# A change to a kernel

A Trainium2 kernel in Tile. Each change is traced through the code before it is run; then its result is given, and at the end why.

## The inputs

From the reference program:

~~~python
D_MODEL = 1024
BATCH = 1
SEQ = 512
DEPTH = 1
DEC_BATCH = 8
DEC_SEQ = 4
PAST_LEN = 4096
PAGE_SIZE = 128
D_RNN = D_MODEL
N_LRU_BLOCKS = 8
LRU_BLOCK = D_RNN // N_LRU_BLOCKS
CONV_LRU = 4
LRU_C = 8.0
N_HEADS = 8
N_KV = 2
HEAD_DIM = D_MODEL // N_HEADS
WINDOW = 128
N_BUCKETS = 32
MAX_EXACT = N_BUCKETS // 2
MAX_DISTANCE = 128
D_FF = 4 * D_MODEL
CONV_FF = 3
EPS = 1e-6
Q_COLS = N_HEADS * HEAD_DIM
KV_COLS = N_KV * HEAD_DIM
IN_COLS = D_RNN + Q_COLS + 2 * KV_COLS + 2 * D_MODEL
kernel_name = "hawk_swa_sink_convffn_step"
_drawn_inputs = setup_inputs
def setup_inputs(seed: int = 0) -> dict:
    key = jax.random.key(seed)
    ks = jax.random.split(key, 32)
    nrm = lambda k, shape, s: s * jax.random.normal(k, shape, jnp.float32)
    u = jax.random.uniform(ks[20], (DEPTH, D_RNN), jnp.float32, 0.9, 0.999)
    sa = u ** (1.0 / LRU_C)
    return {
        "x_prompt": nrm(ks[0], (BATCH, SEQ, D_MODEL), 1.0),
        "x_sample": nrm(ks[1], (DEC_BATCH, DEC_SEQ, D_MODEL), 1.0),
        "state_lru_h": nrm(ks[2], (DEPTH, DEC_BATCH, D_RNN), 0.5),
        "state_lru_conv": nrm(ks[3], (DEPTH, DEC_BATCH, CONV_LRU - 1, D_RNN), 1.0),
        "cache_win_k": nrm(ks[4], (DEPTH, DEC_BATCH, WINDOW, N_KV, HEAD_DIM), 1.0),
        "cache_win_v": nrm(ks[5], (DEPTH, DEC_BATCH, WINDOW, N_KV, HEAD_DIM), 1.0),
        "state_ffn_conv": nrm(ks[6], (DEPTH, DEC_BATCH, CONV_FF - 1, 2 * D_FF), 1.0),
        "norm_mix_pre": 1.0 + nrm(ks[7], (DEPTH, D_MODEL), 0.05),
        "norm_mix_post": 1.0 + nrm(ks[8], (DEPTH, D_MODEL), 0.05),
        "norm_ffn_pre": 1.0 + nrm(ks[9], (DEPTH, D_MODEL), 0.05),
        "norm_ffn_post": 1.0 + nrm(ks[10], (DEPTH, D_MODEL), 0.05),
        "w_in": nrm(ks[11], (DEPTH, D_MODEL, IN_COLS), D_MODEL ** -0.5),
        "conv_lru_w": nrm(ks[12], (DEPTH, CONV_LRU, D_RNN), CONV_LRU ** -0.5),
        "conv_lru_b": nrm(ks[13], (DEPTH, D_RNN), 0.01),
        "lru_wr": nrm(ks[14], (DEPTH, N_LRU_BLOCKS, LRU_BLOCK, LRU_BLOCK), LRU_BLOCK ** -0.5),
        "lru_br": nrm(ks[15], (DEPTH, D_RNN), 0.1),
        "lru_wi": nrm(ks[16], (DEPTH, N_LRU_BLOCKS, LRU_BLOCK, LRU_BLOCK), LRU_BLOCK ** -0.5),
        "lru_bi": nrm(ks[17], (DEPTH, D_RNN), 0.1),
        "lru_lambda": jnp.log(sa) - jnp.log1p(-sa),
        "w_lru_o": nrm(ks[18], (DEPTH, D_RNN, D_MODEL), D_RNN ** -0.5),
        "w_attn_o": nrm(ks[19], (DEPTH, Q_COLS, D_MODEL), Q_COLS ** -0.5),
        "w_out": nrm(ks[21], (DEPTH, D_MODEL, D_MODEL), D_MODEL ** -0.5),
        "attn_sink": nrm(ks[22], (DEPTH, N_HEADS), 1.0),
        "rel_bias": nrm(ks[23], (N_BUCKETS, N_HEADS), 0.5),
        "w_up": nrm(ks[24], (DEPTH, D_MODEL, 2 * D_FF), D_MODEL ** -0.5),
        "ffn_conv_w": nrm(ks[25], (DEPTH, CONV_FF, 2 * D_FF), CONV_FF ** -0.5),
        "ffn_conv_b": nrm(ks[26], (DEPTH, 2 * D_FF), 0.01),
        "w_down": nrm(ks[27], (DEPTH, D_FF, D_MODEL), D_FF ** -0.5),
    }
def setup_inputs(seed=0):
    import zlib
    import numpy as np
    out = dict(_drawn_inputs(seed))
    spreads = {}
    factors = {'ffn_conv_b': 6.958}
    for name, (base, spread) in spreads.items():
        noise = np.random.default_rng([zlib.crc32(name.encode()), seed]).standard_normal(out[name].shape)
        drawn = base * np.exp(spread * noise) if base else spread * noise
        out[name] = __import__('jax').numpy.asarray(drawn.astype(out[name].dtype))
    for name, factor in factors.items():
        out[name] = (out[name] * factor).astype(out[name].dtype)
    return out
~~~

## The kernel

This version passes the check below. Parts that the changes do not touch are left out, as marked.

~~~python
import math
from contextlib import ExitStack
import numpy as np
import concourse.bass as bass
import concourse.tile as tile
from concourse import mybir
from concourse.masks import make_identity
from concourse._compat import with_exitstack
F32 = mybir.dt.float32
F32R = mybir.dt.float32r
AF = mybir.ActivationFunctionType
ALU = mybir.AluOpType
AX = mybir.AxisListType
P = 128
D = 1024
KD = D // P
SEQ = 512
DB = 8
DT = 4
NS = DB * DT
NT = SEQ + NS
HALF = ((0, 256), (256, NT))
HALF2 = ((0, 272), (272, NT))
HN = 272
BP = SEQ - HN
NH = 8
NKV = 2
HD = 128
WIN = 128
NBK = 32
# ... lines 31 to 36 left out
SKEY = 2 * WIN + NKV * NS
# ... lines 38 to 59 left out
FB = (1.0,)
LASTS = 4
HELD = 5
TY = 1
TX = 4
DNS = 5
LAST_PLACES = {29: ('p3', 'p1', 'a22'), 30: ('p3', 'p1', 'a22'), 31: ('p1', 'a22')}
FIRST = 5
# ... lines 68 to 74 stand in the diff
def _bucket(d):
    n = np.maximum(d, 0)
    nf = np.maximum(n, 1).astype(np.float32)
    large = 16 + (np.log(nf / np.float32(16)) / np.float32(math.log(8.0)) * np.float32(16)).astype(np.int32)
    return np.where(n < 16, n, np.minimum(large, NBK - 1))
def _shape_constants():
    t = np.arange(WIN)
    ohp = np.zeros((NBK, WIN), np.float32)
    ohp[_bucket(WIN - 1 - t), t] = 1.0
    ohs = np.zeros((DT, NBK, SKEY), np.float32)
    msk = np.full((2, DB // 2, NH, DT, SKEY), NEG, np.float32)
    for tq in range(DT):
        for kv in range(NKV):
            hs = slice(4 * kv, 4 * kv + 4)
            for j in range(WIN):
                dd = tq + WIN - j
                if 0 <= dd < WIN:
                    ohs[tq, _bucket(np.array(dd)), kv * WIN + j] = 1.0
                    msk[:, :, hs, tq, kv * WIN + j] = 0.0
            for b in range(DB):
                for tk in range(DT):
                    dd = tq - tk
                    if 0 <= dd < WIN:
                        col = 2 * WIN + kv * NS + b * DT + tk
                        ohs[tq, _bucket(np.array(dd)), col] = 1.0
                        msk[b // 4, b % 4, hs, tq, col] = 0.0
    hsel = np.zeros((NH, DB // 2, NH, DT), np.float32)
    for h in range(NH):
        hsel[h, :, h, :] = 1.0
    return {
        "c_ohp": ohp,
        "c_ohs": ohs.reshape(DT * NBK, SKEY),
        "c_msk": msk.reshape(2, P, SKEY),
        "c_hsel": hsel.reshape(NH, P),
    }
@with_exitstack
def hawk_step(ctx, tc, I, O):
    nc = tc.nc
    act, dve, pool, pe = nc.scalar, nc.vector, nc.gpsimd, nc.tensor
    keep = ctx.enter_context(tc.tile_pool(name="const", bufs=1))
# ... lines 115 to 117 left out
    rp = ctx.enter_context(tc.tile_pool(name="raw", bufs=RAW_BUFS))
# ... lines 119 to 124 left out
    cp = mixer.enter_context(tc.tile_pool(name="mixer_const", bufs=1))
    mixer.enter_context(tc.manual_schedule(engines={act.engine, dve.engine, pool.engine}))
    def S(name, dt=F32):
        return sp.tile([P, SLOT], dt, tag="s", name=name)
    def T(name, dt=F32):
        return tp.tile([P, FLAT + 4], dt, tag="t", name=name)
    def RAW(name):
        return rp.tile([P, D], F32, tag="raw", name=name)
    def PM(name):
        return psm.tile([P, 512], F32, tag="mm", name=name)
    def PX(name):
        return psx.tile([P, 512], F32, tag="aux", name=name)
    def SM(name, shape, tag="sm"):
        return smp.tile(shape, F32, tag=tag, name=name)
    def f32(ap):
        return ap.bitcast(F32)
    def mm(out, l, r, start, stop):
        pe.matmul(out, l, r, start=start, stop=stop)
    def sub(out, a, b):
        dve.tensor_tensor(out=out, in0=a, in1=b, op=ALU.subtract)
    def mul(out, a, b):
        dve.tensor_tensor(out=out, in0=a, in1=b, op=ALU.mult)
    def add(out, a, b):
# ... lines 148 to 154 stand in the diff
    def sides():
        for e in sorted((e for e in side if e[0] <= now[0]), key=lambda e: e[:2]):
            try:
                e[0] = now[0] + (next(e[2]) or 1)
            except StopIteration:
                side.remove(e)
    def tick(target=0, dt=1):
        now[0] += dt
# ... lines 163 to 171 stand in the diff
            f()
        last.clear()
# ... lines 174 to 183 stand in the diff
    def wsrc(key):
        kind = key[0]
        if kind in ("wr", "wi"):
            return I["lru_" + kind][0, 4 * key[1]:4 * key[1] + 4].rearrange("n c d -> c n d")
        w = {"in": w_in, "lo": I["w_lru_o"][0], "ao": I["w_attn_o"][0], "out": I["w_out"][0]}[kind]
        c = key[-1]
        return w[:, c * P:(c + 1) * P].rearrange("(k p) n -> p k n", p=P)
    qkv_order = (16, 18, 8, 9, 10, 11, 17, 19, 12, 13, 14, 15)
    order = [("in", c) for c in qkv_order]
    order += [("in", c) for c in range(8)]
    order += [("in", 28 + c) for c in range(5)] + [("wg", 0)] + [("in", 28 + c) for c in range(5, 8)]
    order += [("ao", c) for c in range(8)] + [("wg", 1)]
    order += [("in", 20 + c) for c in range(8)]
    order += [("lo", c) for c in range(8)]
    order += [("out", c) for c in range(8)]
    wpos = {k: i for i, k in enumerate(order)}
    in_slots = {("out", c) for c in range(3, 8)} | {("in", c) for c in qkv_order[3:FIRST]}
    wraw, wunits, wnext = {}, {}, [0]
    def wname(i):
        return "_".join(str(z) for z in order[i])
    def wload(i):
        key = order[i]
        raw = wraw[i] = rp.tile([P, KD, P], F32, tag="raw", name="raw_" + wname(i))
        if key[0] == "wg":
            for z, nme in enumerate(("lru_wr", "lru_wi")):
                nc.sync.dma_start(out=raw[:, 4 * z:4 * z + 4, :],
                                  in_=I[nme][0, 4 * key[1]:4 * key[1] + 4].rearrange("n c d -> c n d"))
        else:
            nc.sync.dma_start(out=raw, in_=wsrc(key))
    def wclaim(target):
        target = min(target, 2 * len(order))
        for i in range(len(wraw), min(len(order), (target + 1) // 2 + 2)):
            if target:
                wload(i)
# ... lines 218 to 224 stand in the diff
            if order[i] in in_slots:
                t_ = S(f"w{x}{u}_{wname(i)}", F32R)[:, 0:512]
                t_ = t_.rearrange("p (k n) -> p k n", k=4)
            else:
# ... lines 229 to 235 stand in the diff
        (eng or dve).tensor_tensor(out=hl[1], in0=raw, in1=f32(hl[0]), op=ALU.subtract)
    def upto(key, a, look):
        return 2 * (wpos[key] + look) + a + 1
    class Full:
        def __init__(self, name, half=HALF):
            self.name, self.half, self.t = name, half, {}
        def alloc(self, k):
            new = S if k or self.name not in APART else (lambda nm, dt: cp.tile([P, SLOT], dt, name=nm))
            self.t[k] = (new(f"{self.name}H{k}", F32R), new(f"{self.name}L{k}", F32R))
            return self.t[k]
        def get(self, k, a, j):
            lo, hi = self.half[a]
            return self.t[k][j][:, lo:hi]
    class Pairs:
        half = HALF2
        def __init__(self, name):
            self.name, self.t = name, {}
        def get(self, k, a, j):
# ... lines 254 to 259 stand in the diff
            wh, wl = (wunits[2 * wpos[key] + k // 4][j][:, k % 4, :] for j in range(2))
            xh, xl = X.get(k, a, 0), X.get(k, a, 1)
            mm(ps[:, :n], wh, xh, k == 0, False)
            mm(ps[:, :n], wh, xl, False, False)
            mm(ps[:, :n], wl, xh, False, k == KD - 1)
    def step(key, X, a, done, target=None, look=2, quick=False):
        first_ = key == order[0] and a == 0
        ps = first_ps if first_ else PM("pm" + "_".join(str(z) for z in key) + f"_{a}")
        if first_:
            pass
        elif quick:
            mmhalf(ps, key, X, a, range(4))
            now[0] += 0.5
# ... lines 273 to 282 stand in the diff
    TOK = [(i * P, P, xp[i * P:(i + 1) * P, :]) for i in range(4)] + [(SEQ, NS, xs)]
    rows_a = cp.tile([32, P], F32, name="rows_a")
    act.dma_start(out=rows_a[0:8, :], in_=I["norm_mix_pre"].rearrange("o (k p) -> (o k) p", p=P))
    warm = keep.tile([P, 1], F32, name="warm")
    act.activation(warm, epst, AF.Sqrt)
    xt = {}
    def xload(i, halves=(0, 1)):
        t0, n, src = TOK[i]
        for z in halves:
            xt[i, z] = S(f"x{i}_{z}")
            nc.sync.dma_start(out=xt[i, z][:n, 0:512], in_=src[:, 512 * z:512 * z + 512])
    raw0 = wraw[0] = rp.tile([P, KD, P], F32, tag="raw", name="raw_" + wname(0))
    for z in range(2):
        xload(0, (z,))
# ... lines 297 to 310 stand in the diff
        nc.sync.dma_start(out=rows_a[r:r + 8, :], in_=I[nme].rearrange("o (k p) -> (o k) p", p=P))
    pv = keep.tile([P, 96], F32, name="pv")
# ... lines 313 to 319 stand in the diff
    for z in range(KEEP):
        dummy(z)
    G_PRE, G_POST, G_FPRE, G_FPOST, C_W, C_B, C_BR, C_BI, C_LAM = 0, 8, 16, 24, 32, 64, 72, 80, 88
    def newton_rstd(r, v, s_, sq):
        act.activation(s_, sq, AF.Sqrt, scale=1.0 / D, bias=epst)
        dve.tensor_scalar(v, sq, 1.0 / D, EPS, ALU.mult, ALU.add)
        dve.reciprocal(r, s_)
        mul(s_, r, r)
        stt(s_, s_, -0.5, v, ALU.mult, ALU.mult)
        stt(r, s_, 1.5, r, ALU.add, ALU.mult)
    h = Full("h")
    for k in range(KD):
        h.alloc(k)
    ss = cp.tile([P, 4, 5], F32, name="ss")
    dve.memset(ss, 1.0)
    def xsquare(i, z, on_act):
        n = TOK[i][1]
        j_, x_, o_ = T(f"jk{i}_{z}")[:n, 0:512], xt[i, z][:n, 0:512], ss[:n, z, i:i + 1]
        if on_act:
            act.activation(j_, x_, AF.Square, accum_out=o_)
        else:
            dve.scalar_tensor_tensor(out=j_, in0=x_, scalar=1.0, in1=x_, op0=ALU.mult, op1=ALU.mult, accum_out=o_)
    def xsquares(i):
        xsquare(i, 0, True)
        xsquare(i, 1, False)
# ... lines 345 to 351 left out
    def hsplit(k, a, ps):
        g = pv[:, G_PRE + k:G_PRE + k + 1]
        act.activation(h.get(k, a, 0), ps, AF.Copy, scale=g)
        stt(h.get(k, a, 1), ps, g, f32(h.get(k, a, 0)), ALU.mult, ALU.subtract)
    xsquare(0, 0, True)
    xsquare(1, 0, False)
    act.copy(pv[:, 0:8], ps0[:, 0:8])
    u0, u1 = wclaim(2)
    first_ps = PM("pm_first")
    def first_mm(k, i0, i1, start=False, stop=False):
        mm(first_ps[:, :256], wunits[k // 4][i0][:, k % 4, :], h.get(k, 0, i1), start, stop)
    ps_ta = []
    def turn_a(z):
        for kk in (2 * z, 2 * z + 1):
# ... lines 366 to 388 stand in the diff
    def keep_a(k):
        act.copy(xn[k][:, 0:256], ps_ta[k // 2][:, k % 2 * 256:k % 2 * 256 + 256])
    def keep_b(k, ps):
        (dve.tensor_copy if k % 4 > 1 else act.copy)(xn[k][:, 256:NT], ps[:, :288])
    def put_away():
# ... lines 394 to 400 stand in the diff
            ps = PX(f"ps_tb{k}")
            for i in (2, 3, 4):
                t0, n, _ = TOK[i]
                pe.transpose(ps[:, t0 - 256:t0 - 256 + n], xtile(i, k), ident[:n, :n])
# ... lines 405 to 410 stand in the diff
        spans = [(TOK[i][0] - t0, TOK[i][1], i) for i in range(i0, i1)]
        n = spans[-1][0] + spans[-1][1]
        last.append(lambda: xrstd(i0, i1))
        for o, w, i in spans:
# ... lines 415 to 425 stand in the diff
        last.extend(lambda k=k: keep_a(k) for k in range(6))
        yield
        turn_b(range(4))
        last.extend(lambda k=k: keep_a(k) for k in (6, 7))
        yield
        turn_b(range(4, KD))
        last.extend(lambda i=i: xsquares(i) for i in (3, 4))
        yield
        yield from roots(2, 5)
        dve.tensor_scalar(rq, ss[:, 1, 0:4], SCALE, None, ALU.mult)
    rows_b = cp.tile([64, P], F32, name="rows_b")
    nc.sync.dma_start(out=rows_b[0:32, :], in_=I["conv_lru_w"].rearrange("o t (k p) -> (o t k) p", p=P))
    for r, nme in ((32, "conv_lru_b"), (40, "lru_br"), (48, "lru_bi"), (56, "lru_lambda")):
        nc.sync.dma_start(out=rows_b[r:r + 8, :], in_=I[nme].rearrange("o (k p) -> (o k) p", p=P))
    fv = keep.tile([P, 256], F32, name="fv")
    rows_f = cp.tile([P, 2, P], F32, name="rows_f")
    fw = I["ffn_conv_w"].rearrange("o t (k p) -> (o t k) p", p=P)
    nc.sync.dma_start(out=rows_f[:, 0, :], in_=fw[0:128, :])
    nc.sync.dma_start(out=rows_f[0:64, 1, :], in_=fw[128:192, :])
    nc.sync.dma_start(out=rows_f[64:128, 1, :], in_=I["ffn_conv_b"].rearrange("o (k p) -> (o k) p", p=P))
    cc = cp.tile([P, 8], F32, name="cc")
    cneg = cp.tile([P, 8], F32, name="cneg")
    la = cp.tile([P, 8], F32, name="la")
    lz = cp.tile([P, 8], F32, name="lz")
    lz2 = cp.tile([P, 8], F32, name="lz2")
    st_rows = [S(f"st_rows{z}") for z in range(2)]
    for z, t_ in enumerate(st_rows):
        zs = slice(512 * z, 512 * z + 512)
        nc.sync.dma_start(out=t_[0:24, 0:512], in_=I["state_lru_conv"][0, :, :, zs].rearrange("b i d -> (b i) d"))
        nc.sync.dma_start(out=t_[24:32, 0:512], in_=I["state_lru_h"][0, :, zs])
    stT = cp.tile([P, KD, 32], F32, name="stT")
    def params():
        ps = PX("ps_rows")
        pe.transpose(ps[:, 0:32], rows_a[:, :], ident[:32, :32])
        pe.transpose(ps[:, 32:96], rows_b[:, :], ident[:64, :64])
        pe.transpose(ps[:, 128:256], rows_f[:, 0, :], ident)
        pe.transpose(ps[:, 256:384], rows_f[:, 1, :], ident)
        px = PX("ps_st")
        for k in range(KD):
            pe.transpose(px[:, k * 32:(k + 1) * 32], st_rows[k // 4][:32, (k % 4) * P:(k % 4 + 1) * P], ident[:32, :32])
# ... lines 466 to 468 left out
        dve.tensor_copy(stT, px[:, 0:256].rearrange("p (k r) -> p k r", k=KD))
# ... lines 470 to 472 left out
        act.activation(la, la, AF.Exp, scale=-1.0)
# ... lines 474 to 476 left out
        pmul = lambda o, x, y: pool.tensor_tensor(out=o, in0=x, in1=y, op=ALU.mult)
        pmul(lz, lz, la)
        pmul(lz2, lz, lz)
        pool.tensor_scalar(cc, lz2, 1.0 / 17.0, 1.0 / 15.0, ALU.mult, ALU.add)
# ... lines 481 to 484 left out
        pool.tensor_scalar(la, lam, -1.0, 0.0, ALU.mult, ALU.max)
        pool.tensor_scalar(cc, cc, 2.0, None, ALU.mult)
        pool.tensor_tensor(out=cc, in0=cc, in1=la, op=ALU.add)
        pool.tensor_scalar(cneg, cc, -8.0, None, ALU.mult)
        pool.tensor_scalar(cc, cc, 8.0, None, ALU.mult)
        yield
    sinkb = cp.tile([P, NH], F32, name="sinkb")
    nc.sync.dma_start(out=sinkb, in_=I["attn_sink"].partition_broadcast(P))
    sink8 = cp.tile([NH, 1], F32, name="sink8")
    nc.sync.dma_start(out=sink8, in_=I["attn_sink"].rearrange("o h -> h o"))
    hsel = cp.tile([NH, P], F32, name="hsel")
    nc.sync.dma_start(out=hsel, in_=I["c_hsel"])
    sinkr = cp.tile([P, 1], F32, name="sinkr")
    lt = cp.tile([P, DB // 2, NH, DT], F32, name="lt")
    pool.memset(lt, 0.0)
    rel4 = cp.tile([P, NH], F32, name="rel4")
    for t in range(DT):
        nc.sync.dma_start(out=rel4[32 * t:32 * t + 32, :], in_=I["rel_bias"])
    biasS = cp.tile([P, 2, SKEY], F32, name="biasS")
# ... lines 504 to 517 stand in the diff
            for b in range(DB // 2):
                pool.tensor_copy(lt[32 * t:32 * t + 32, b, :, t], rel4[32 * t:32 * t + 32, :])
        ohs = T("ohs")[:, 0:SKEY]
        nc.sync.dma_start(out=ohs, in_=I["c_ohs"])
        mk = []
        for g in range(2):
            m_ = T(f"mk{g}")[:, 0:SKEY]
            nc.sync.dma_start(out=m_, in_=I["c_msk"][g])
            mk.append(m_)
        yield 2
        ps = PX("ps_bs")
        mm(ps[:, 0:SKEY], lt.rearrange("p b h t -> p (b h t)"), ohs, True, True)
        mm(ps[:, 384:385], hsel, sink8, True, True)
# ... lines 531 to 535 left out
    def load_rep(hp):
        r = rscr[2 * hp:2 * hp + 2, :]
        pool.dma_start(out=rrep[hp], in_=bass.AP(r.tensor, r.offset, [[3 * WIN, 2], [0, P], [1, 3 * WIN]]))
    def load_btab(hp):
        bt = S(f"btab{hp}")[:, 0:512].rearrange("p (h j) -> p h j", h=2)
        src = rrep[hp][:, :, :]
        a = bass.AP(src.tensor, src.offset + WIN - 1, [[3 * WIN - 1, P], [3 * WIN * P, 2], [1, 2 * WIN]])
        pool.dma_start(out=bt, in_=a)
        btab[hp] = bt
    def cache_shift():
        for src, dst in (("cache_win_k", "s_win_k"), ("cache_win_v", "s_win_v")):
            act.dma_start(out=O[dst][0, :, 0:WIN - DT, :, :].rearrange("b j k d -> b (j k d)"),
                           in_=I[src][0, :, DT:WIN, :, :].rearrange("b j k d -> b (j k d)"))
        yield
    qs = cp.tile([P, DB, NH, DT], F32, name="qs")
    kn = cp.tile([P, NKV, NS], F32, name="kn")
    vn = cp.tile([P, NKV, NS], F32, name="vn")
    Q, K, V, A = Full("q"), Full("k"), Full("v"), Full("a")
    def split_ps(X, k, a, ps, extra=()):
        n = HALF[a][1] - HALF[a][0]
        act.activation(X.get(k, a, 0), ps[:, :n], AF.Copy)
        for dst, src in extra:
            act.copy(dst, src)
        sub(X.get(k, a, 1), ps[:, :n], f32(X.get(k, a, 0)))
    def scaled(dst, ps, a):
        lo, hi = HALF[a]
        mul(dst, ps[:, :hi - lo], rep[:, lo:hi])
# ... lines 563 to 568 left out
    def k_out(kv, kt):
        px = PX(f"pk{kv}")
        pe.transpose(px[:, 0:P], kt, ident)
# ... lines 572 to 576 left out
    def k_done(kv, a, ps):
        t = T(f"ks{kv}_{a}")
        scaled(t[:, 0:HALF[a][1] - HALF[a][0]], ps, a)
        if a == 0:
            K.alloc(kv)
            last.append(lambda: split_ps(K, kv, a, t))
        else:
            kt = SM(f"klast{kv}", [P, P])
            last.append(lambda: split_ps(K, kv, a, t, [(kn[:, kv, :], t[:, 256:288]), (kt, t[:, 128:256])]))
            start_at(now[0] + 2, k_out(kv, kt))
    vtmp = {}
    def v_tok(kv, v):
        px = PX(f"pv{kv}")
        for n in range(4):
            pe.transpose(px[:, n * P:(n + 1) * P], v[:, n * P:(n + 1) * P], ident)
        yield
        vh, vl = V.alloc(kv)
        act.activation(vh[:, 0:512], px, AF.Copy)
# ... lines 595 to 599 left out
    def v_done(kv, a, ps):
        lo, hi = HALF[a]
        if a == 0:
            vtmp[kv] = T(f"v{kv}")
        v = vtmp[kv]
        scaled(v[:, lo:hi], ps, a)
        if a == 1:
            act.copy(vn[:, kv, :], v[:, SEQ:NT])
            start_at(now[0] + 1, v_tok(kv, v))
    def softmax_a(s3, nh, sink, nm):
        st = SM("st_" + nm, [P, 6, 2], "st")
        mx, ng, sm, dn, ex = (st[:, z, :nh] for z in range(5))
        dve.tensor_reduce(mx, s3, AX.X, ALU.max)
        dve.tensor_tensor(out=mx, in0=mx, in1=sink, op=ALU.max)
        dve.tensor_scalar(ng, mx, -1.0, None, ALU.mult)
        sub(dn, sink, mx)
        for j in range(nh):
            act.activation(s3[:, j, :], s3[:, j, :], AF.Exp, bias=ng[:, j:j + 1], accum_out=sm[:, j:j + 1])
        act.activation(ex, dn, AF.Exp)
        return sm, ex
    def softmax_b(s3, nh, sm, ex):
# ... lines 621 to 627 stand in the diff
            mul(qs[:, :, hd, :], qs[:, :, hd, :], r)
        yield
    pvps = {}
    def attn_unit(hp, n):
        kv, np_ = hp // 2, n // 2
        nk = 1 if n == 0 else 2
        w = nk * P
        k0 = (n + 1) * P - w
        kh, kl = (K.t[kv][j][:, k0:k0 + w] for j in range(2))
        ps = PX(f"psc{hp}_{n}")
        for j in range(2):
            qh, ql = (Q.t[2 * hp + j][z][:, n * P:(n + 1) * P] for z in range(2))
            o = ps[:, j * w:(j + 1) * w]
            mm(o, qh, kh, True, False)
            mm(o, ql, kh, False, False)
            mm(o, qh, kl, False, True)
        yield
        s = T(f"s{hp}_{n}")
        s3 = s[:, 0:2 * w].rearrange("p (h j) -> p h j", h=2)
        stt(s3, ps[:, 0:2 * w].rearrange("p (h j) -> p h j", h=2), rq[:, n:n + 1], btab[hp][:, :, 2 * WIN - w:2 * WIN],
            ALU.mult, ALU.add)
        se = softmax_a(s3, 2, sinkb[:, 2 * hp:2 * hp + 2], f"{hp}_{n}")
        yield
        softmax_b(s3, 2, *se)
        yield
        pt = PX(f"pt{hp}_{n}")
        for ch in range(nk):
            for j in range(2):
                pe.transpose(pt[:, (2 * ch + j) * P:(2 * ch + j + 1) * P], s3[:, j, ch * P:(ch + 1) * P], ident)
        yield
        tH, tL = T(f"tH{hp}_{n}", F32R), T(f"tL{hp}_{n}", F32R)
        act.activation(tH[:, 0:2 * w], pt[:, 0:2 * w], AF.Copy)
        sub(tL[:, 0:2 * w], pt[:, 0:2 * w], f32(tH[:, 0:2 * w]))
        yield
        if n % 2 == 0:
            pvps[hp] = PX(f"pvp{hp}_{np_}")
        pvp = pvps[hp]
        o = pvp[:, (n % 2) * 256:(n % 2 + 1) * 256]
        for ch in range(nk):
            vh, vl = (V.t[kv][z][:, k0 + ch * P:k0 + (ch + 1) * P] for z in range(2))
            th, tl = (x[:, ch * 256:(ch + 1) * 256] for x in (tH, tL))
            mm(o, vh, th, ch == 0, False)
            mm(o, vl, th, False, False)
            mm(o, vh, tl, False, ch == nk - 1)
        if n % 2 == 1:
            yield
            for j in range(2):
                hd = 2 * hp + j
# ... lines 676 to 678 left out
                oh, ol = (A.get(hd, 0, z) if np_ == 0 else A.t[hd][z][:, 256:512] for z in range(2))
                oh, ol = (x.rearrange("p (n q) -> p n q", n=2) for x in (oh, ol))
                act.activation(oh, src, AF.Copy)
                sub(ol, src, f32(oh))
    vnt = cp.tile([NKV * NS, HD], F32, name="vnt")
    pso = [None]
    def sample_rows():
        px = PX("pkn")
        pe.transpose(px[:64, 0:P], kn.rearrange("p k n -> p (k n)"), ident)
        pe.transpose(px[:64, P:2 * P], vn.rearrange("p k n -> p (k n)"), ident)
# ... lines 689 to 692 left out
        for t_, dst in ((knt, "s_win_k"), (vnt, "s_win_v")):
# ... lines 694 to 696 left out
    def sample_attn(g):
# ... lines 698 to 705 left out
        for half in range(2):
            px = PX(f"pkc{g}{half}")
            for b in range(2):
                for kv in range(NKV):
                    c0 = (2 * b + kv) * P
                    pe.transpose(px[:, c0:c0 + P], kraw[:, 2 * half + b, kv * HD:(kv + 1) * HD], ident)
            pxs.append(px)
        yield
        for half in range(2):
            kt = S(f"kcT{g}{half}")
            act.activation(kt[:, 0:512], pxs[half], AF.Copy)
            kcT.append(kt)
        yield
        ps = PX(f"pss{g}")
        qg = qs[:, 4 * g:4 * g + 4, :, :].rearrange("p b h t -> p (b h t)")
        mm(ps[:, 2 * WIN:SKEY], qg, kn.rearrange("p k n -> p (k n)"), True, True)
        for b in range(4):
            mm(ps[32 * b:32 * b + 32, 0:2 * WIN], qs[:, 4 * g + b, :, :].rearrange("p h t -> p (h t)"),
               kcT[b // 2][:, (b % 2) * 256:(b % 2) * 256 + 256], True, True)
        yield
        s = T(f"ss{g}")
        stt(s[:, 0:SKEY], ps[:, 0:SKEY], SCALE, biasS[:, g, :], ALU.mult, ALU.add)
        s3 = s[:, 0:SKEY].rearrange("p (o j) -> p o j", o=1)
        se = softmax_a(s3, 1, sinkr, f"smp{g}")
        yield
        softmax_b(s3, 1, *se)
        yield
        px = PX(f"pst{g}")
        pe.transpose(px[:, 0:P], s[:, 0:P], ident)
        pe.transpose(px[:, P:2 * P], s[:, P:2 * P], ident)
        pe.transpose(px[:64, 2 * P:3 * P], s[:, 2 * P:SKEY], ident)
        yield
        pt = T(f"spt{g}")
        dve.tensor_copy(pt[:, 0:2 * P], px[:, 0:2 * P])
        dve.tensor_copy(pt[:64, 2 * P:3 * P], px[:64, 2 * P:3 * P])
        po = PX(f"pso{g}")
        mm(po[:, 0:HD], pt[:64, 2 * P:3 * P], vnt, True, False)
        for kv in range(NKV):
            for b in range(4):
                mm(po[32 * b:32 * b + 32, 0:HD], pt[:, kv * P + 32 * b:kv * P + 32 * b + 32],
                   vraw[:, b, kv * HD:(kv + 1) * HD], False, kv == NKV - 1)
        yield
        so = T(f"so{g}")[:, 0:HD]
        dve.tensor_copy(so, po[:, 0:HD])
        yield
        px = PX(f"psot{g}")
        pe.transpose(px[:, 0:P], so, ident)
        yield
        ov = px[:, 0:P].rearrange("p (b h t) -> p b h t", b=4, h=NH)
        for hd in range(NH):
            oh, ol = (A.t[hd][z][:, SEQ + 16 * g:SEQ + 16 * g + 16].rearrange("p (b t) -> p b t", b=4)
                      for z in range(2))
            act.activation(oh, ov[:, :, hd, :], AF.Copy)
            sub(ol, ov[:, :, hd, :], f32(oh))
    stage = cp.tile([P, KD, 36], F32, name="stage")
    L = Full("l", HALF2)
    xrt, xc, rg, lt_t = {}, {}, {}, {}
    def xr_done(c, a, ps):
        if a == 0:
            xr = xrt[c] = T(f"xr{c}")
# ... lines 766 to 768 left out
            scaled(xr[:, 3:259], ps, 0)
            return
        xr = xrt[c]
        smpv = xr[:, SEQ + 3:SEQ + 3 + 7 * DB].rearrange("p (b i) -> p b i", b=DB)
        mul(xr[:, 259:515], ps[:, 0:256], rep[:, 256:512])
        mul(smpv[:, :, 3:7], ps[:, 256:288].rearrange("p (b t) -> p b t", b=DB),
            rep[:, SEQ:NT].rearrange("p (b t) -> p b t", b=DB))
# ... lines 776 to 782 stand in the diff
        for t in range(1, 4):
            wv = pv[:, C_W + 8 * t + c:C_W + 8 * t + c + 1]
            stt(xc[c][:, 0:FLAT], xr[:, t:t + FLAT], wv, xc[c][:, 0:FLAT], ALU.mult, ALU.add)
        pool.tensor_copy(stage[:, c, 0:3], xr[:, SEQ:SEQ + 3])
        pool.tensor_copy(stage[:, c, 3:27].rearrange("p (b i) -> p b i", b=DB), smpv[:, :, 4:7])
    def gates(c):
        xH, xL = T(f"xcH{c}", F32R), T(f"xcL{c}", F32R)
        act.activation(xH[:, 0:FLAT], xc[c][:, 0:FLAT], AF.Copy)
        sub(xL[:, 0:FLAT], xc[c][:, 0:FLAT], f32(xH[:, 0:FLAT]))
        rg[c] = cp.tile([P, SLOT], F32, name=f"rg{c}") if c < RG_APART else S(f"rg{c}")
        yield
        pss = []
        for z in range(2):
            wh, wl = (wunits[2 * wpos["wg", c // 4] + z][j][:, c % 4, :] for j in range(2))
            for a in range(2):
                f0 = slice(a * (FLAT // 2), (a + 1) * (FLAT // 2))
                ps = PX(f"pg{z}{a}_{c}")
                o = ps[:, :FLAT // 2]
                mm(o, wh, xH[:, f0], True, False)
                mm(o, wh, xL[:, f0], False, False)
                mm(o, wl, xH[:, f0], False, True)
                pss.append(ps)
        yield
        ig = T(f"ig{c}")
        for z, bcol, dst in ((0, C_BR, rg[c]), (1, C_BI, ig)):
# ... lines 808 to 813 stand in the diff
        t1 = lt_t[c] = T(f"lt{c}")[:, 0:FLAT]
        act.activation(r_t := T(f"th{c}")[:, 0:FLAT], r, AF.Tanh, scale=cc[:, c:c + 1])
        act.activation(r, r, AF.Exp, scale=cneg[:, c:c + 1])
        a2 = t1
        pool.tensor_tensor(out=a2, in0=r, in1=r, op=ALU.mult)
        yield
        stt(t1, a2, 1.0, r_t, ALU.add, ALU.mult)
        dve.tensor_scalar(t1, t1, 0.0, None, ALU.max)
        pool.memset(t1[:, 0:1], 1.0)
    def lru_scan(c):
        r, t1, ix = rg[c], lt_t[c], xc[c]
        act.activation(t1, t1, AF.Sqrt)
        pool.tensor_tensor(out=ix[:, 0:FLAT], in0=ix[:, 0:FLAT], in1=t1, op=ALU.mult)
# ... lines 827 to 830 left out
        hs = T(f"hs{c}")
        dve.tensor_tensor_scan(hs[:, 0:FLAT], r[:, 0:FLAT], ix[:, 0:FLAT], 0.0, ALU.mult, ALU.add)
# ... lines 833 to 835 left out
        oh, ol = (x[:, SEQ:NT].rearrange("p (b t) -> p b t", b=DB) for x in (lh, ll))
        act.activation(lh[:, 0:SEQ], hs[:, 0:SEQ], AF.Copy)
        act.activation(oh, hv[:, :, 0:4], AF.Copy)
# ... lines 839 to 842 left out
    def lru_states():
        o_t = rp.tile([36, D], F32, tag="raw", name="lru_rows")
        for hf in range(2):
            px = PX(f"plr{hf}")
            for j in range(4):
                pe.transpose(px[:36, j * P:(j + 1) * P], stage[:, 4 * hf + j, :], ident)
            yield
            dve.tensor_copy(o_t[:, hf * 512:(hf + 1) * 512], px[:36, :])
        pool.dma_start(out=O["p_lru_conv"][0, 0], in_=o_t[0:3, :])
        pool.dma_start(out=O["s_lru_conv"][0].rearrange("b i d -> (b i) d"), in_=o_t[3:27, :])
        pool.dma_start(out=O["p_lru_h"][0], in_=o_t[27:28, :])
        pool.dma_start(out=O["s_lru_h"][0], in_=o_t[28:36, :])
        yield
    def once(f, *args):
        f(*args)
# ... lines 858 to 869 stand in the diff
    start_at(19, sample_rows())
    start_at(SAMPLE[0] - 4, scale_qs())
    for g in range(2):
        start_at(SAMPLE[g] - 3, sample_attn(g))
    for c in range(8):
        start_at(GATES[c], gates(c))
        start_at(EXPS[c], lru_exp(c))
        start_at(SCANS[c], lru_scan(c))
    handlers = {16: (k_done, 0), 17: (k_done, 1), 18: (v_done, 0), 19: (v_done, 1)}
    for hd in range(NH):
# ... lines 880 to 883 left out
    for z, c in enumerate(qkv_order[:FIRST]):
        step(("in", c), h, 0, in_done(c), target=2 * z + 4 if z + 2 <= FIRST else 2 * FIRST)
    for z, c in enumerate(qkv_order[:FIRST]):
        step(("in", c), h, 1, in_done(c), target=2 * FIRST + (0, 2, 4, 6, 6)[z])
    for c in qkv_order[FIRST:]:
# ... lines 889 to 891 left out
        for a in range(2):
            step(("in", c), h, a, lambda a, ps, c=c: xr_done(c, a, ps))
    sg, gl = {}, {}
    def gate_done(dst, c, name, raw):
        def f(a, ps):
            lo, hi = HALF[a]
            if a == 0:
# ... lines 899 to 905 stand in the diff
    for c in range(8):
        raw = 42 + 2 * c < GATES[0] + 1
        for a in range(2):
            step(("in", 28 + c), h, a, gate_done(sg, c, "ga", raw), look=1 if now[0] + 1 >= GATES[0] else 2)
        if raw:
            start_at(GATES[0] + c + 1, once(gate_later, sg, c))
    def ao_done(c):
        def f(a, ps):
            lo, hi = HALF[a]
            mul(sg[c][:, lo:hi], sg[c][:, lo:hi], ps[:, :hi - lo])
        return f
    for c in range(8):
        for a in range(2):
            step(("ao", c), A, a, ao_done(c), look=1 if now[0] + 1 <= GATES[3] + 2 else 2)
    for c in range(8):
        raw = 75 + 2 * c > GATES[7] + 1 and c < 7
        for a in range(2):
            step(("in", 20 + c), h, a, gate_done(gl, c, "gl", raw), look=1 if now[0] + 1 <= GATES[7] + 2 else 2)
        if raw:
            start_at(SCANS[7] + c - 1, once(gate_later, gl, c))
    start_at(now[0] + 8, lru_states())
    x1 = [S(f"x1_{k}") for k in range(KD)]
    def x_again():
        for k in range(KD):
            nc.sync.dma_start(out=x1[k][:, 0:NT], in_=xdram[k])
        yield
    start_at(now[0] + 3, x_again())
    M = Pairs("m")
    def lo_done(c):
        def f(a, ps):
            lo, hi = HALF2[a]
            g = gl[c][:, lo:hi]
            mul(g, g, ps[:, :hi - lo])
            pool.tensor_tensor(out=g, in0=g, in1=sg[c][:, lo:hi], op=ALU.add)
            def split_m():
                act.activation(M.get(c, a, 0), g, AF.Copy)
                sub(M.get(c, a, 1), g, f32(M.get(c, a, 0)))
            late.append(split_m)
# ... lines 944 to 948 left out
    def stats(acc, nch, nm, more=None):
        ps = PX("pst_" + nm)
        for z in range(nch):
            mm(ps[:, z:z + 1], acc[:, z * P:(z + 1) * P], ones[:, 0:1], z == 0, more is None and z == nch - 1)
        for z in range(nch if more is not None else 0):
            mm(ps[:, z:z + 1], more[:, z * P:(z + 1) * P], ones[:, 0:1], False, z == nch - 1)
# ... lines 955 to 958 left out
    def diag(r, n, nm):
        dg = T("dg_" + nm)
        for z in range((n + P - 1) // P):
            w = min(P, n - z * P)
            dve.tensor_scalar(dg[:, z * P:z * P + w], ident[:, :w], r[:, z:z + 1], None, ALU.mult)
        return dg
    def spread(dg, n, nm):
        rep = PX("rep_" + nm)
        mm(rep[:, :n], ones, dg[:, :n], True, True)
        return rep
# ... lines 969 to 1004 left out
    def norm_chain(a, acc):
# ... lines 1006 to 1008 left out
        with tc.high_priority(offset=HP):
            r = stats(acc, nch, f"m{a}")
            yield YS[a]
            dg = diag(r, n, f"m{a}")
        yield YA[a]
        with tc.high_priority(offset=HP):
            rep = spread(dg, n, f"m{a}")
# ... lines 1016 to 1043 left out
        with tc.high_priority(offset=HP):
            r = stats(acc2, nch, f"f{a}")
            yield YS[a]
            dg = diag(r, n, f"f{a}")
        yield YB[a]
        with tc.high_priority(offset=HP):
            rep = spread(dg, n, f"f{a}")
# ... lines 1051 to 1108 left out
        def f(a, ps):
            lo, hi = HALF2[a]
            n = hi - lo
            act.activation(mt[c][:, lo:hi], ps[:, :n], AF.Copy)
            sq_sum(acc, mt[c][:, lo:hi], n, c == 0, f"wo{a}_{c}")
        return f
    QL = 32 // CH - 1
# ... lines 1116 to 1144 left out
        if key[0] in "eq":
# ... lines 1146 to 1156 left out
        if key in raws:
# ... lines 1158 to 1172 left out
            raws[key] = raw = rp.tile([P, KD, P], F32, tag="raw", name=nm)
# ... lines 1174 to 1180 left out
        if key[0] in "eq":
# ... lines 1182 to 1202 left out
    def do_high(key):
        src, hl = source(key), []
# ... lines 1205 to 1213 left out
    def do_low(key):
        hl, src = usplit[key]
# ... lines 1216 to 1257 left out
    def product(ps, ws, nm, start, stop):
        for k in range(4):
            wh, wl = (ws[j][:, k, :] for j in range(2))
# ... lines 1261 to 1306 left out
    turn, todo = [0], {}
# ... lines 1308 to 1351 left out
        ps, e = pst.setdefault(p_, {}), e_.setdefault(p_, {})
# ... lines 1353 to 1394 left out
    def down(q, c, a, done):
        lo, hi = HALF[a]
        ps = PM(f"pmdn_{q}_{c}_{a}")
        for k in range(CH):
            wh, wl = (usplit["dl", k, c // 4][j][:, c % 4, :] if q == QL else usplit["dn", q, c][j][:, k, :]
# ... lines 1400 to 1406 left out
        def f(a, ps):
            lo, hi = HALF[a]
            if q == 0:
                if a == 0:
                    ft[c] = S(f"ft{c}")
                act.activation(ft[c][:, lo:hi], ps[:, :hi - lo], AF.Copy)
            else:
                add(ft[c][:, lo:hi], ft[c][:, lo:hi], ps[:, :hi - lo])
# ... lines 1415 to 1478 left out
    def finish_b(acc):
        lo, hi = HALF[1]
        n = hi - lo
        dg = diag(stats(acc, 3, "o1", sq7), n, "o1")
        yield FB[0]
        rep = spread(dg, n, "o1")
# ... lines 1485 to 1490 left out
    def rows_t(i):
        t0, nn, _ = TOK[i]
        dst = yp[t0:t0 + nn, :] if i < 4 else ys
# ... lines 1494 to 1503 left out
        def f(a, ps):
            lo, hi = HALF[a]
            n = hi - lo
            f_ = ft[c][:, lo:hi]
            add(f_, f_, ps[:, :n])
            if c < 7:
                sq_sum(acc, f_, n, c == 0, f"ft{a}_{c}")
            else:
                sq_sum(sq7, f_, n, True, "")
# ... lines 1513 to 1522 left out
    def tokens(i, kk):
        ps = PM(f"ptok{i}_{kk}")
        t = slice(i * P, (i + 1) * P)
        for k in range(CH):
            wh, wl = (usplit["dl", k, kk][j].rearrange("p k n -> p (k n)") for j in range(2))
# ... lines 1528 to 1549 left out
    def ends(z):
        ps = PM(f"pend{z}")
        o = ps[:, 0:256]
        for k in range(CH):
            wh, wl = (usplit["dl", k, 1][j].rearrange("p k n -> p (k n)")[:, 256 * z:256 * z + 256]
# ... lines 1555 to 1587 left out
        ps = tokens(i, kk)
# ... lines 1589 to 1632 left out
def kernel(**inputs):
# ... lines 1634 to 1636 left out
    arrays, I, O = {}, {}, {}
    for name in _INS:
        a = np.ascontiguousarray(inputs[name])
        arrays[f"in_{name}_dram"] = a
        I[name] = nc.dram_tensor(f"in_{name}_dram", a.shape, mybir.dt.from_np(a.dtype), kind="ExternalInput").ap()
    for name, a in _shape_constants().items():
        arrays[f"in_{name}_dram"] = a
        I[name] = nc.dram_tensor(f"in_{name}_dram", a.shape, mybir.dt.from_np(a.dtype), kind="ExternalInput").ap()
    for i, (name, shape) in enumerate(_OUTS):
        O[name] = nc.dram_tensor(f"out_{i}_dram", shape, F32, kind="ExternalOutput").ap()
# ... lines 1647 to 1650 left out
~~~

## The check

Each version is built for the chip and then run in the instruction-level simulator with its race detector on. The run must end, and the outputs must be finite and agree with the reference within bounds. A version can fail by a data race, a semaphore race, a deadlock, NaN or inf, wrong values, a read of memory that it has not written, or a refusal by the build. The simulator fills memory that was never written with NaN and refuses most reads of bytes that still belong to an earlier tile. Tile gives a tile its slot at its first write; tiles of one tag take their slots in the order in which the code first writes them, while other ready work may be reordered; a deadlock over slots is found when the kernel is built.

## Change 1, to the kernel above

~~~diff
--- before.py
+++ after.py
@@ -68,7 +68,8 @@
 ATTN = (8, 10, 12, 14, 16, 18, 20, 22, 24, 27, 30, 33, 36, 39, 42, 45)
 SAMPLE = (41, 46)
 WARM = 5
-KEEP = 2
+KEEP = 3
+FILL = 2
 GATES = (51, 53, 55, 57, 73, 74, 75, 76)
 EXPS = (58, 59, 60, 61, 78, 79, 80, 81)
 SCANS = (62, 63, 65, 67, 82, 83, 85, 86)
@@ -148,7 +149,7 @@
         dve.tensor_tensor(out=out, in0=a, in1=b, op=ALU.add)
     def stt(out, a, s_, b, op0, op1):
         dve.scalar_tensor_tensor(out=out, in0=a, scalar=s_, in1=b, op0=op0, op1=op1)
-    side, now, serial, late, last = [], [0], [0], [], []
+    side, now, serial, late, last, mids, after = [], [0], [0], [], [], [], []
     def start_at(t, gen):
         serial[0] += 1
         side.append([t, serial[0], gen])
@@ -163,9 +164,12 @@
         todo = late[:]
         late.clear()
         split = [wsplit_hi(u) for u in wclaim(target)]
-        sides()
         for f in todo:
             f()
+        sides()
+        for f in after:
+            f()
+        after.clear()
         for u in split:
             wsplit_lo(*u)
         for f in last:
@@ -174,10 +178,10 @@
     def flush():
         while side or late:
             tick()
+    ones = keep.tile([P, P], F32, name="ones")
+    pool.memset(ones, 1.0)
     ident = keep.tile([P, P], F32, name="ident")
     make_identity(nc, ident)
-    ones = keep.tile([P, P], F32, name="ones")
-    pool.memset(ones, 1.0)
     epst = keep.tile([P, 1], F32, name="epst")
     pool.memset(epst, EPS)
     w_in, w_up, w_dn = I["w_in"][0], I["w_up"][0], I["w_down"][0]
@@ -218,7 +222,7 @@
         got = list(range(wnext[0], target))
         wnext[0] = max(wnext[0], target)
         return got
-    def wsplit_hi(un):
+    def wsplit_hi(un, eng=None):
         i, u = un // 2, un % 2
         hl = []
         for x in "hl":
@@ -229,7 +233,10 @@
                 t_ = wp.tile([P, 4, P], F32R, tag="w", name=f"w{x}{u}_{wname(i)}")
             hl.append(t_)
         raw = wraw[i][:, 4 * u:4 * u + 4, :]
-        act.activation(hl[0], raw, AF.Copy)
+        if eng is None:
+            act.activation(hl[0], raw, AF.Copy)
+        else:
+            eng.tensor_copy(hl[0], raw)
         wunits[un] = hl
         return raw, hl
     def wsplit_lo(raw, hl, eng=None):
@@ -254,6 +261,17 @@
             if (k // 2, a) not in self.t:
                 self.t[k // 2, a] = [S(f"{self.name}{x}{k // 2}_{a}", F32R) for x in "HL"]
             return self.t[k // 2, a][j][:, (k % 2) * HN:(k % 2 + 1) * HN]
+    def mmhalf_low_last(ps, key, X, a):
+        wh, wl = ([wunits[2 * wpos[key] + k // 4][j][:, k % 4, :] for k in range(KD)] for j in range(2))
+        n = X.half[a][1] - X.half[a][0]
+        for k in range(KD):
+            mm(ps[:, :n], wh[k], X.get(k, a, 0), k == 0, False)
+            mm(ps[:, :n], wh[k], X.get(k, a, 1), False, False)
+        for f in mids:
+            f()
+        mids.clear()
+        for k in range(KD):
+            mm(ps[:, :n], wl[k], X.get(k, a, 0), False, k == KD - 1)
     def mmhalf(ps, key, X, a, ks=range(KD)):
         n = X.half[a][1] - X.half[a][0]
         for k in ks:
@@ -273,10 +291,14 @@
             sides()
             mmhalf(ps, key, X, a, range(4, 8))
             done(a, ps)
+        elif len(wunits) <= 2 * FIRST and a == 0 and key in order[1:3]:
+            mmhalf_low_last(ps, key, X, a)
         else:
             mmhalf(ps, key, X, a)
         tick(upto(key, a, look) if target is None else target, 0.5 if quick else 1)
-        if not quick:
+        if first_:
+            after.append(lambda: mids.insert(1, lambda: done(a, ps)))
+        elif not quick:
             (last if len(wunits) <= 2 * FIRST and a == 0 else late).append(lambda: done(a, ps))
     xp = I["x_prompt"][0]
     xs = I["x_sample"].rearrange("b t d -> (b t) d")
@@ -297,14 +319,14 @@
         xload(1, (z,))
         nc.sync.dma_start(out=raw0[:, 4 * z:4 * z + 4, :], in_=wsrc(order[0])[:, 4 * z:4 * z + 4, :])
     wload(1)
+    relx = cp.tile([NBK, NH], F32, name="relx")
+    nc.sync.dma_start(out=relx, in_=I["rel_bias"])
+    ohp = T("ohp")[:NBK, 0:WIN]
+    nc.sync.dma_start(out=ohp, in_=I["c_ohp"])
     xload(2)
     wload(2)
     xload(3)
     xload(4)
-    relx = cp.tile([NBK, NH], F32, name="relx")
-    nc.sync.dma_start(out=relx, in_=I["rel_bias"])
-    ohp = T("ohp")[:NBK, 0:WIN]
-    nc.sync.dma_start(out=ohp, in_=I["c_ohp"])
     wload(3)
     wload(4)
     for r, nme in ((8, "norm_mix_post"), (16, "norm_ffn_pre"), (24, "norm_ffn_post")):
@@ -313,7 +335,7 @@
     pw = PM("ps_warm")
     ps0 = PX("ps_rows_a0")
     def dummy(z):
-        mm(pw[:, (z % 4) * P:(z % 4 + 1) * P], ones, ident, True, True)
+        mm(pw[:, (z % 4) * P:(z % 4 + 1) * P], ones, ones, True, True)
     for z in range(WARM):
         dummy(z)
     pe.transpose(ps0[:, 0:8], rows_a[0:8, :], ident[0:8, 0:8])
@@ -366,23 +388,29 @@
             ps_ta.append(PX(f"ps_ta{kk}"))
             for q in range(4):
                 pe.transpose(ps_ta[-1][:, q * P:(q + 1) * P], xtile(q % 2, 2 * kk + q // 2), ident)
+    def first_low(z):
+        for k in range(4 * z, 4 * z + 4):
+            first_mm(k, 1, 0, stop=k == KD - 1)
     turn_a(0)
+    for z in range(FILL):
+        dummy(z)
     ks = (0, 2, 1, 3, 4, 6, 5, 7)
     for q, k in enumerate(ks):
-        if q == 4:
-            xsquare(1, 1, False)
-            wsplit_lo(*wsplit_hi(u1), eng=pool)
+        if q in (0, 4):
+            raw, hl = wsplit_hi((u0, u1)[q // 4], eng=dve)
         hsplit(k, 0, ps_ta[k // 2][:, k % 2 * 256:k % 2 * 256 + 256])
-        if q == 0:
-            wsplit_lo(*wsplit_hi(u0), eng=pool)
+        if q in (0, 4):
+            wsplit_lo(raw, hl, eng=pool)
         first_mm(k, 0, 0, start=q == 0)
-        if q:
+        if q not in (0, 4):
             first_mm(ks[q - 1], 0, 1)
-        if q == 2:
+        if q == 3:
+            first_mm(k, 0, 1)
+            first_low(0)
             turn_a(1)
     first_mm(ks[-1], 0, 1)
-    for k in range(KD):
-        first_mm(k, 1, 0, stop=k == KD - 1)
+    first_low(1)
+    xsquare(1, 1, False)
     xn = [S(f"xn{k}") for k in range(KD)]
     xdram = drp.tile([KD, P, NT], F32, name="xdram")
     tb = []
@@ -394,7 +422,7 @@
         for k in range(KD):
             pool.dma_start(out=xdram[k], in_=xn[k][:, 0:NT])
             yield
-    rep = S("rep")
+    rep = cp.tile([P, NT], F32, name="rep")
     rq = cp.tile([P, 4], F32, name="rq")
     def turn_b(ks):
         for k in ks:
@@ -405,6 +433,7 @@
             tb.append(ps)
             last.append(lambda k=k, ps=ps: hsplit(k, 1, ps[:, :288]))
         last.extend(lambda k=k, ps=tb[k]: keep_b(k, ps) for k in ks)
+    ps_ohp = []
     def roots(i0, i1):
         dg = T(f"dg_{i0}")
         t0 = TOK[i0][0]
@@ -415,11 +444,19 @@
             last.append(lambda o=o, w=w, i=i: dve.tensor_scalar(dg[:, o:o + w], ident[:, :w], ss[:, 1, i:i + 1], None,
                                                                 ALU.mult))
         yield
-        ps = PX(f"ps_rep{i0}")
-        mm(ps[:, 0:n], ones, dg[:, 0:n], True, True)
-        act.copy(rep[:, t0:t0 + n], ps[:, 0:n])
+        def spread_roots():
+            ps = PX(f"ps_rep{i0}")
+            mm(ps[:, 0:n], ones, dg[:, 0:n], True, True)
+            if not i0:
+                mm(ps[:NH, 256:256 + WIN], relx, ohp, True, True)
+                ps_ohp.append(ps)
+            act.copy(rep[:, t0:t0 + n], ps[:, 0:n])
+        if i0:
+            spread_roots()
+        else:
+            mids.insert(0, spread_roots)
     def norms():
-        last.append(lambda: xsquare(0, 1, True))
+        xsquare(0, 1, True)
         yield from roots(0, 2)
         last.append(lambda: xsquares(2))
         yield
@@ -504,14 +541,12 @@
     rscr = drp.tile([NH, 3 * WIN], F32, name="rscr")
     rrep = [drp.tile([2, P, 3 * WIN], F32, name=f"rrep{hp}") for hp in range(4)]
     btab = {}
+    rvec = T("rvec")[:NH, 0:3 * WIN]
     def attn_tables():
-        ps = PX("ps_ohp")
-        mm(ps[:NH, 0:WIN], relx, ohp, True, True)
-        rvec = T("rvec")[:NH, 0:3 * WIN]
         pool.memset(rvec, NEG)
         yield
-        dve.tensor_copy(rvec[:, WIN:2 * WIN], ps[:NH, 0:WIN])
-        pool.dma_start(out=rscr, in_=rvec)
+        mids.append(lambda: dve.tensor_copy(rvec[:, WIN:2 * WIN], ps_ohp[0][:NH, 256:256 + WIN]))
+        mids.append(lambda: pool.dma_start(out=rscr, in_=rvec))
         yield
     def sample_tables():
         for t in range(DT):
@@ -621,7 +656,7 @@
         add(sm, sm, ex)
         dve.reciprocal(sm, sm)
         for j in range(nh):
-            dve.tensor_scalar(s3[:, j, :], s3[:, j, :], sm[:, j:j + 1], None, ALU.mult)
+            after.append(lambda j=j: act.activation(s3[:, j, :], s3[:, j, :], AF.Copy, scale=sm[:, j:j + 1]))
     def scale_qs():
         r = rep[:, SEQ:NT].rearrange("p (b t) -> p b t", b=DB)
         for hd in range(NH):
@@ -776,7 +811,7 @@
         xc[c] = S(f"xc{c}")
         act.activation(xc[c][:, 0:FLAT], xr[:, 0:FLAT], AF.Identity, bias=pv[:, C_B + c:C_B + c + 1],
                        scale=pv[:, C_W + c:C_W + c + 1])
-        late.append(lambda: xr_taps(c))
+        after.append(lambda: xr_taps(c))
     def xr_taps(c):
         xr = xrt[c]
         smpv = xr[:, SEQ + 3:SEQ + 3 + 7 * DB].rearrange("p (b i) -> p b i", b=DB)
@@ -808,6 +843,7 @@
             for a in range(2):
                 f0 = slice(a * (FLAT // 2), (a + 1) * (FLAT // 2))
                 act.activation(dst[:, f0], pss[2 * z + a][:, :FLAT // 2], AF.Sigmoid, bias=pv[:, bcol + c:bcol + c + 1])
+        yield
         mul(xc[c][:, 0:FLAT], ig[:, 0:FLAT], xc[c][:, 0:FLAT])
     def lru_exp(c):
         r = rg[c][:, 0:FLAT]
@@ -858,12 +894,12 @@
         yield
     start_at(1, norms())
     start_at(13, put_away())
-    start_at(3, attn_tables())
+    start_at(1, attn_tables())
     start_at(9, params())
     start_at(14, cache_shift())
     for hp in range(4):
-        start_at((4, 6, 13, 20)[hp], once(load_rep, hp))
-        start_at((5, 10, 17, 26)[hp], once(load_btab, hp))
+        start_at((3, 5, 11, 18)[hp], once(load_rep, hp))
+        start_at((4, 8, 15, 24)[hp], once(load_btab, hp))
     start_at(12, sample_tables())
     for u, (hp, n) in enumerate((hp, n) for hp in range(4) for n in range(4)):
         start_at(ATTN[u], attn_unit(hp, n))
@@ -899,7 +935,7 @@
                 dst[c] = S(f"{name}{c}")
             scaled(dst[c][:, lo:hi], ps, a)
             if a == 1 and not raw:
-                gate_later(dst, c)
+                start_at(now[0] + 1, once(gate_later, dst, c))
         return f
     def gate_later(dst, c):
         act.activation(dst[c][:, 0:NT], dst[c][:, 0:NT], AF.Sigmoid)
~~~

### Trace

1. The diff, hunk by hunk.
 - Constants: `KEEP` goes from 2 to 3, and `FILL = 2` is new.
 - Lists `mids` and `after` are new.
 - `tick`: `todo` now runs before `sides()`, and `after` runs behind it.
 - `ones` is made before `ident`.
 - `wsplit_hi` takes an engine.
 - `mmhalf_low_last` is new. It runs `mids` between the high and low products.
 - `step`: the first `done` goes through `after` into `mids`.
 - The `relx` and `ohp` loads move earlier, and `dummy` multiplies `ones` by `ones`.
 - The first product is reordered and the high part of its weights is made by `dve`.
 - `rep` moves from tag "s" to `cp`.
 - `roots` gets `spread_roots`, which shares its bank with the `ohp` product.
 - `norms`: `xsquare(0, 1, True)` is issued at once.
 - `attn_tables`, `softmax_b`, `xr_taps`, `gates`, the table loads and `gate_later` are retimed.

2. First product. `ks` is 0,2,1,3,4,6,5,7.
 - q=0 issues high(0), q=1 high(2) and hl(0), q=2 high(1) and hl(2).
 - q=3 issues high(3), hl(1) and hl(3), then low 0..3, then `turn_a(1)`.
 - q=4 splits u1 before high(4). q=5..7 issue hl(4), hl(6) and hl(5). The tail issues hl(7) and low 4..7, with stop at k=7.
 - All 24 products occur once, the start is first, and `ps_ta[2]` exists before q=4. This closes.

3. `dummy` in the FILL loop writes `pw` before the first `first_mm`. `first_ps` gets its slot at its own first write, and `ones` is full after its memset. This closes. The `dve.tensor_copy` into F32R reads and writes SBUF, and other DVE outputs here are F32R too, so the operand is legal. The low part subtracts whatever was stored in the high part.

4. Are all `ss` entries ready for `xrstd(0, 2)`? `xsquare` for (0,0), (1,0) and (1,1) comes before any tick. (0,1) is issued in tick 1's `sides()`, and `xrstd` is in that tick's `last`. This closes.

5. `mids`, run by hand.
 - Tick 1: `norms` queues the dg writes in `last`, and `attn_tables` memsets `rvec`. The first `done` is then put into `after`.
 - Step 1 (`order[1]`) finds `mids` empty.
 - Tick 2: `norms` inserts `spread_roots`, `attn_tables` appends the copy and the DMA, and `after` inserts the first `done` at index 1.
 - Step 2 (`order[2]`, `len(wunits)` = 6) runs spread, done, copy, DMA.
 - So `rep[:, 0:256]` is written before `k_done(0, 0)` reads it.
 - `load_rep(0)` at tick 3 follows the `rscr` DMA, and `load_btab(0)` follows at tick 4. This closes.

6. Shared bank of `ps_rep0`: columns 0:256, then 256:384 with start=True. The Trainium skill's PSUM page says `first_mm` clears bits and not data. The first group is finished by then, so its data stays. This closes.

7. Does moving `todo` ahead of `sides()` expose a read? The second half of `rep` is written by `spread_roots()` of `roots(2, 5)`, which still runs directly inside `sides()`. The phases of `norms`, one per tick because each bare `yield` adds 1:
 - tick 1: first part of `roots(0, 2)`
 - tick 2: its end, and `xsquares(2)` queued
 - tick 3: `keep_a` for 0..5
 - tick 4: `turn_b(range(4))`
 - tick 5: `turn_b(range(4, KD))`
 - tick 6: first part of `roots(2, 5)`, dg in `last`
 - tick 7: `act.copy(rep[:, t0:t0 + n], ...)` with t0=256, n=288

8. The consumers.
 - Steps 0..4 are a=0 and make ticks 1..5.
 - Step 5 is `("in", 16)` with a=1. It ticks to 6, then appends its `done` to `late`, since a is 1.
 - Step 6 is `("in", 18)` with a=1 and ticks to 7. There `todo = late[:]` holds step 5's `done`.
 - The old order was `sides()`, which wrote `rep[:, 256:544]`, then `todo`.
 - The new order is `for f in todo: f()`, then `sides()`.

9. Could that `done` defer its read? The handler is `k_done` with kv=0, a=1. It calls `scaled(t[:, 0:288], ps, a)` at once, which is `mul(dst, ps[:, :hi - lo], rep[:, lo:hi])` with lo=256, hi=544. Only `split_ps` and `k_out` are deferred. `in_done` lies among omitted lines, but `handlers` names `k_done` directly.

10. Could Tile still order the write first? The multiply is traced before the ACT copy, so the copy becomes a later writer behind a read. DVE and ACT are also manually scheduled. `rep` is a fresh `cp` tile in which only columns 0:256 have been written. Columns 256:544 have no earlier writer under that name, so the suspicion holds on every schedule.

11. Remaining places.
 - `softmax_b` puts its scalings in `after`, which is flushed in the same tick before the unit's next phase transposes `s3`. This closes.
 - `xr_taps` in `after` runs in the tick of `xr_done`. This closes.
 - The extra `yield` in `gates` ends before EXPS: at the closest, GATES 57 against 61.
 - `rep` adds 2176 bytes per partition to `cp`. The pool sizes are left out.

12. Weighing. The certain fault, and the earliest met, is the tick-7 multiply over `rep[:, 256:544]` before its write. Its bytes are the simulator's fill, NaN. The primary event is the read of unwritten memory, and NaN is the alternative label. No race is involved, since the accesses are ordered the wrong way round. The forecast is a failure by an unwritten read.

Verdict before the run: it reads memory that it has not written, or goes out of bounds (chance of passing: 7 in 100).

### Result

The version read memory that it had not written, or went out of bounds.

~~~text
RuntimeError: Attempt to read data for sbuf tensor rep_256 (id: 61) accessed memory that's uninitialized
~~~

## Trying a fix

Steps 7 to 10 of the trace found this fault. The message's `rep_256` is the tile `rep`, whose columns 256:544 the `done` of `order[0]` with a=1 reads in tick 7. That `done` must run behind `sides()` there, as `after` does; later users of these columns come from tick 8 on and need no patch.

~~~diff
--- before.py
+++ after.py
@@ -299,4 +299,6 @@
         if first_:
             after.append(lambda: mids.insert(1, lambda: done(a, ps)))
+        elif key == order[0]:
+            after.append(lambda: done(a, ps))
         elif not quick:
             (last if len(wunits) <= 2 * FIRST and a == 0 else late).append(lambda: done(a, ps))
~~~

The entry joins `after` once tick 6 is over, so tick 7 runs `spread_roots` first, then `k_done`, and its `split_ps` still falls into tick 7's `last`. Every other step keeps the new order, and `k_out` stays at tick 9. No tile or slot is added. The build already passed, which speaks against a slot deadlock. What remains is a second early read in left-out lines, such as `in_done`, that the first fault hid. Chance of passing: 82 in 100.

The patched version passed the check.

The run confirms that putting this one `done` behind `sides()` is enough for the check; the patched version was not run on a chip. The patch cures the fault: the multiply in `k_done` is now traced after the copy that fills its columns. It gives up the new order, `todo` before `sides()`, for the a=1 `done` of `order[0]` only. The printed lines show no other place to mend.

## Why change 1 failed

The rule is the check's: no read of memory the kernel has not written. A reader traced before its only writer gets no dependence on that writer. Before the change, `sides()` stood before the loop over `todo`, so the copy was traced first. A chip would be harmed too (not run): the code multiplies K by whatever bytes SBUF holds there.

The trace in hindsight. The forecast was right. Steps 7 and 8 decided it, by placing the `rep[:, 256:544]` write in `sides()` of tick 7 and the pending `done` in `todo` of that same tick. Step 9 held that `scaled` is not deferred, and step 10 that no earlier writer covers those columns. Step 9 partly rested on the left-out `in_done`, taking the handler from `handlers`; the message about `rep` and the pass of the patched version, which moves only this `done`, support that. The pool sizes in step 11 stayed left out; the build evidently reached the simulator. The pass shows no second fault behind the first.

To carry over. When a change reorders the queues inside a software-scheduled tick, list each range of a tile written by one queue and read by the other, and count the tick of that range's first write and first read; where both fall in one tick, the traced order decides.
